# A change to a kernel

A Trainium2 kernel in raw Bass. Each change is traced through the code before it is run; then its result is given, and at the end why.

## The inputs

From the reference program:

~~~python
D_MODEL = 1024
BATCH = 1
SEQ = 256
DEPTH = 2
MLA_HEADS = 6
MLA_Q_RANK = 384
MLA_KV_RANK = 256
MLA_NOPE = 64
MLA_ROPE = 32
MLA_QK = MLA_NOPE + MLA_ROPE
MLA_V = 64
DIFF_HEADS = 4
DIFF_QK = 64
DIFF_V = 2 * DIFF_QK
GQA_HEADS = 6
GQA_KV_HEADS = 2
GQA_GROUP = GQA_HEADS // GQA_KV_HEADS
GQA_DIM = 64
GRID_W = 64
Q_BLOCK = 128
ROPE_THETA = 10000.0
EPS = 1e-6
FFN_HIDDEN = -(-(8 * D_MODEL) // (3 * 256)) * 256
IN_SIZES = [
    MLA_Q_RANK, MLA_KV_RANK, MLA_ROPE,
    DIFF_HEADS * 2 * DIFF_QK, DIFF_HEADS * 2 * DIFF_QK, DIFF_HEADS * DIFF_V,
    GQA_HEADS * GQA_DIM, GQA_KV_HEADS * GQA_DIM, GQA_KV_HEADS * GQA_DIM,
]
IN_WIDTH = sum(IN_SIZES)
IN_OFFSETS = [int(v) for v in np.cumsum(IN_SIZES)[:-1]]
MIX_WIDTH = MLA_HEADS * MLA_V + DIFF_HEADS * DIFF_V + GQA_HEADS * GQA_DIM
POOL_GROUPS = 4
POOL_WINDOWS = (2, 4, 8, 16)
POOL_WIDTH = 3 * D_MODEL // 8
POOL_GROUP_DIM = POOL_WIDTH // POOL_GROUPS
CONV_WIDTH = 3 * D_MODEL // 8
HEAD_DIM = 64
CONV_K = 3
def setup_inputs(seed=0):
    out = dict(first_inputs(seed))
    for name, value in second_inputs(seed + 1).items():
        if name != "x":
            out[name + "_2"] = value
    return out
def setup_inputs(seed=0):
    import zlib
    import numpy as np
    out = dict(_drawn_inputs(seed))
    spreads = {}
    factors = {'mla_q_norm': 8.0,
     'mla_kv_norm': 8.0,
     'mla_q_gain': 8.0,
     'mla_k_gain': 8.0,
     'diff_q_gain': 2.79,
     'diff_out_gain': 2.895,
     'gqa_q_gain': 8.0,
     'gqa_k_gain': 8.0,
     'norm_mix_pre_2': 3.499,
     'norm_mix_post_2': 5.174,
     'pool_scale_2': 4.071,
     'norm_mem_pre_2': 5.235,
     'norm_mem_post_2': 5.22,
     'norm_memkv_2': 3.581,
     'norm_ffn_pre_2': 3.696,
     'norm_ffn_post_2': 5.362}
    for name, (base, spread) in spreads.items():
        noise = np.random.default_rng([zlib.crc32(name.encode()), seed]).standard_normal(out[name].shape)
        drawn = base * np.exp(spread * noise) if base else spread * noise
        out[name] = __import__('jax').numpy.asarray(drawn.astype(out[name].dtype))
    for name, factor in factors.items():
        out[name] = (out[name] * factor).astype(out[name].dtype)
    return out
~~~

## The kernel

This version passes the check below. Parts that the changes do not touch are left out, as marked.

~~~python
import math
from contextlib import ExitStack
import numpy as np
import concourse.bass as bass
from concourse import mybir
F32 = mybir.dt.float32
F32R = mybir.dt.float32r
I32 = mybir.dt.int32
ALU = mybir.AluOpType
ACT = mybir.ActivationFunctionType
AX = mybir.AxisListType
P = 128
DM = 1024
T = 256
QT = T // P
DEPTH = 2
KD = DM // P
EPS = 1e-6
PAIR = 2 * T
MLA_H, MLA_QR, MLA_KVR, NOPE, ROPE, MLA_V = 6, 384, 256, 64, 32, 64
MLA_QK = NOPE + ROPE
DIF_H, DIF_D = 4, 64
# ... lines 23 to 42 left out
DH, DHD = 4, 64
AW = NG * DH * DHD
ROT = DHD // 4
MEM_H, MEM_D = 4, DM // 8
# ... lines 47 to 51 left out
CHUNK = 12 * P
RAW = 5
SPLIT = 4
BANKS = 3
# ... lines 56 to 107 left out
    at, n = {}, 0
    for k, a in cols.items():
        at[k] = (n, n + a.shape[1])
        n += a.shape[1]
    return at, np.ascontiguousarray(np.concatenate(list(cols.values()), 1))
class Stream:
    def __init__(self):
        self.blocks, self.used = [], []
    def add(self, source, row, rows, cols):
        width = sum(n for _, n in cols)
        if not self.used or self.used[-1] + width > CHUNK:
            self.used.append(0)
        place = (len(self.used) - 1, self.used[-1], rows, width)
        self.used[-1] += width
        self.blocks.append((source, row, cols, place))
        return place
# ... lines 124 to 128 left out
        for source, row, cols, (c, o, rows, width) in self.blocks:
# ... lines 130 to 135 left out
    def __init__(self, name, stream, source, operand, cols, rows, feature=True):
        self.name, self.operand, self.feature = name, operand, feature
        self.tiles = [[(k,) + stream.add(source, r, n, c) for k, (r, n) in enumerate(rows)] for c in cols]
def even(k, n=P):
    return [(i * n, n) for i in range(k)]
def first_jobs(stream):
    jobs = {}
    def job(name, *a, **k):
        jobs[name] = Job(name, stream, *a, **k)
    def cols(first, tiles, w=P):
# ... lines 146 to 175 left out
def second_jobs(stream):
    jobs = {}
    def job(name, *a, **k):
        jobs[name] = Job(name, stream, *a, **k)
    def cols(first, tiles, w=P):
# ... lines 181 to 232 left out
    at, n = {}, 0
    for name, c in gain_columns(block):
        at[name] = n
# ... lines 236 to 238 left out
    at, n = gain_places(block)
# ... lines 240 to 259 left out
class Signals:
    def __init__(self, ctx, nc, known, before=None, layers=1):
        self.ctx, self.nc, self.known, self.before, self.layers = ctx, nc, known or {}, before, layers
        self.sems = before.sems if before else {}
        self.marks, self.credit, self.last, self.writing = {}, {}, {}, None
    def sem(self, what):
        if what not in self.sems:
            self.sems[what] = self.ctx.enter_context(self.nc.semaphore(what))
        return self.sems[what]
    def mark(self, what, key=0):
        keys = self.marks.setdefault(what, [])
        assert key not in keys, (what, key)
        keys.append(key)
        self.last[self.writing] = what, key
        return self.sem(what), 1
    def own(self, layer):
        return self.at(layer, *self.last[self.writing])
    def previous(self, layer, what):
        return self.sem(what), layer * len(self.known.get(what, "?")) + self.start(what)
    def start(self, what):
        n = self.credit.get(what, 0)
        if self.before:
            n += self.before.start(what) + self.before.layers * len(self.before.known.get(what, ()))
        return n
# ... lines 284 to 289 stand in the diff
        return self.sem(what), layer * total + (last + 1 - total) + self.start(what)
def transformer(nc, known, stream_a, jobs_a, stream_b, jobs_b, const_at,
                x_in, mem_in, pos_in, w_a, w_b, gains_a, gains_b, consts, out):
# ... lines 293 to 299 stand in the diff
        end = (nc.sbuf_usable_end - base) // 4
        cursor = [0]
        def place(name, cols, dt=F32, at=None):
            cols = (cols,) if isinstance(cols, int) else cols
            n = math.prod(cols)
            if at is None:
# ... lines 306 to 319 left out
        whi = [place(f"weights_hi{i}", CHUNK, F32R) for i in range(SPLIT)]
        wlo = [place(f"weights_lo{i}", CHUNK, F32R) for i in range(SPLIT)]
        X = place("x", (KD, T))
        Y = place("y", (KD, T))
# ... lines 324 to 326 left out
        ROOT = place("root", PAIR)
        RSTD = place("rstd", PAIR)
        T1 = place("t1", PAIR)
        T2 = place("t2", PAIR)
        ROW = place("row", 64)
# ... lines 332 to 342 left out
        ident, ones, blocks = const("ident"), const("ones"), const("blocks")
# ... lines 344 to 351 left out
        QK = a1.place("qk", (24, T))
        DV = a1.place("dif_v", (QT, DIF_H * DIF_V))
        GV = a1.place("gqa_v", (QT, GQA_KV * GQA_D))
# ... lines 355 to 375 left out
        VB = b1.place("v_b", (QT, AW))
# ... lines 377 to 382 left out
        PB = b1.place("probs_b", (NG, QT, P))
# ... lines 384 to 386 left out
        PIN = place("pool_in", (NP_, PAD + T), F32, yat)
# ... lines 388 to 403 left out
        MK = b2.place("mem_k", (MEM_H, T))
        MVB = b2.place("mem_v", (QT, MW))
        MQ = b2.place("mem_q", (MEM_H, T))
# ... lines 407 to 415 left out
        bank = [ctx.enter_context(nc.psum_tensor(f"bank{i}", [P, PAIR], F32)) for i in range(BANKS)]
        score_bank = [ctx.enter_context(nc.psum_tensor(f"scores{i}", [P, PAIR], F32)) for i in range(2)]
# ... lines 418 to 422 left out
        arrived = {0: [ctx.enter_context(nc.semaphore(f"a_arrived{i}")) for i in range(RAW)],
                   1: [ctx.enter_context(nc.semaphore(f"b_arrived{i}")) for i in range(RAW)]}
# ... lines 425 to 429 left out
        class Plan:
# ... lines 431 to 435 left out
            def bank(self, name):
                return bank[self.uses[name] % BANKS]
            def last_chunk(self, name):
                return self.jobs[name].tiles[-1][-1][1]
        def split_hi(pl, act, l, upto):
            s = pl.s
            while pl.hi_next < min(upto + 1, pl.stream.chunks):
# ... lines 443 to 445 left out
                if c < SPLIT:
                    act.wait_ge(*s.last_user(l, "split_free", c, SPLIT))
                else:
                    act.wait_ge(*s.at(l, "split_free", c - SPLIT))
                nc.scalar.activation(whi[c % SPLIT][:, 0:n], raw[c % RAW][:, 0:n], ACT.Copy).then_inc(*s.mark("weights_hi", c))
                pl.hi_next += 1
        def split_lo(pl, dve, l, upto):
            s = pl.s
            while pl.lo_next < min(upto + 1, pl.stream.chunks):
# ... lines 455 to 457 left out
                nc.vector.tensor_tensor(wlo[c % SPLIT][:, 0:n], raw[c % RAW][:, 0:n],
                                        whi[c % SPLIT][:, 0:n].bitcast(F32), ALU.subtract).then_inc(*s.mark("raw_free", c))
                pl.lo_next += 1
        def start_use(pl, pe, l, name):
            n = pl.uses[name]
            assert n == pl.next_use, (name, n, pl.next_use)
            pl.next_use += 1
            if n >= BANKS:
                pe.wait_ge(*pl.s.at(l, *pl.freed[n - BANKS]))
            return bank[n % BANKS]
        def free_split(pl, ins):
# ... lines 469 to 474 stand in the diff
            hi, lo, ready = pl.operands[job.operand]
            first = True
            for t, tile in enumerate(job.tiles):
                for k, (slot, c, o, rows, width) in enumerate(tile):
                    if c != pl.chunk_at:
                        pe.wait_ge(*s.at(l, "raw_free", c))
                        pl.chunk_at = c
                    if (job.operand, slot) not in pl.ready:
                        pe.wait_ge(*s.at(l, *ready(slot)))
# ... lines 484 to 486 left out
                    if job.feature:
                        dst = ps[0:width, t * T:(t + 1) * T]
# ... lines 489 to 493 left out
                    else:
                        for m in range(QT):
                            dst = ps[:, m * width:(m + 1) * width]
# ... lines 497 to 502 left out
                    if o + width == pl.stream.used[c]:
                        pl.unfreed = c
                        if tile is not job.tiles[-1] or not last_k:
                            free_split(pl, ins)
            ins.then_inc(*s.mark("filled", name))
        def load_root_table(tag):
            n = 52 + ("n1", "n2", "n3", "mem", "p1", "p2", "p3", "latent").index(tag)
            nc.scalar.activation(ROW[:, n:n + 1], eps_col, ACT.Sqrt)
        def scalar_norm(pl, act, l, tag, src, ready):
            s = pl.s
# ... lines 513 to 519 stand in the diff
            nc.scalar.activation(ROOT[:, 0:T], pl.bank(f"{tag}_sum")[:, 0:T], ACT.Sqrt, scale=1.0 / DM, bias=eps_col)\
              .then_inc(*s.mark("norm_root", tag))
        def squares_of(tag):
            return MSQ if tag == "mem" else SQ
        def tensor_norm(pl, pe, l, tag):
            s = pl.s
            branch = {"p1": "out", "p2": "mo", "p3": "down"}.get(tag)
            ps = start_use(pl, pe, l, f"{tag}_sum")
            for k in range(KD):
# ... lines 529 to 533 left out
                ins = nc.tensor.matmul(ps[:, 0:T], ones, squares_of(tag)[:, k, :], start=(k == 0), stop=(k == KD - 1))
            ins.then_inc(*s.mark("filled", f"{tag}_sum"))
        def vector_rstd(pl, dve, l, tag, n=T):
            s = pl.s
            dve.wait_ge(*s.own(l))
            dve.wait_ge(*s.at(l, "norm_root", tag))
            nc.vector.reciprocal(RSTD[:, 0:n], ROOT[:, 0:n]).then_inc(*s.mark("norm_rstd", tag))
            dve.wait_ge(*s.at(l, "norm_rstd", tag))
# ... lines 542 to 555 stand in the diff
            for k in range(KD):
                act.wait_ge(*s.at(l, "norm_n", (tag, k)))
                nc.scalar.activation(hi[:, k, :], src[:, k, :], ACT.Copy).then_inc(*s.mark("norm_hi", (tag, k)))
        eps_col = ROW[:, 63:64]
        class Heads:
# ... lines 561 to 589 left out
        def tensor_values(pl, pe, l, h, u):
            s, un = pl.s, h.units[u]
            pe.wait_ge(*s.at(l, "head_probs_t", u))
            o, rows = un["out"]
# ... lines 594 to 606 left out
        def vector_weights(pl, dve, l, h, n):
# ... lines 608 to 618 left out
            else:
# ... lines 620 to 622 left out
                for m in range(QT):
                    ins = nc.vector.scalar_tensor_tensor(out=pr[:, m, :], in0=pr[:, m, :], scalar=ROW[:, r + 4 + m:r + 5 + m],
# ... lines 625 to 649 left out
        NLAM = ROW[:, 32:33]
        ga, _ = gain_places(0)
        def gain_a(name, k=0):
            return LA[:, ga[name] + k:ga[name] + k + 1]
# ... lines 654 to 657 left out
        order_a = [("norm", "n1")]
        for j in plain:
            order_a.append(("job", j))
        order_a += [("job", "dq0"), ("job", "dq1"), ("latent", 0), ("turn", "dq0"), ("job", "dk0"), ("turn", "dq1"),
                    ("job", "dk1"), ("turn", "dk0"), ("job", "g0"), ("turn", "dk1"), ("job", "g1"), ("turn", "g0"),
                    ("job", "dv0"), ("turn", "g1"), ("job", "dv1"), ("job", "gv")]
        late = [f"uq{i}" for i in range(3)] + [f"uk{i}" for i in range(3)] + ["uv0", "uv1"]
        prev = None
        for j in late:
            order_a.append(("job", j))
# ... lines 668 to 674 stand in the diff
            order_a += [("job", f"gate{i}"), ("job", f"up{i}")]
        order_a += [("job", f"down{i}") for i in range(4)]
        def free_a(name):
            if name in ("cq0", "cq1", "ckv"):
                return ("latent_sq", name)
# ... lines 680 to 692 left out
        uses_a = []
        for kind, name in order_a:
            if kind == "norm":
                uses_a.append((f"{name}_sum", ("norm_root", name)))
            elif kind == "job":
                uses_a.append((name, free_a(name)))
            elif kind == "latent":
# ... lines 700 to 708 stand in the diff
            "ckv": (MH[:, 3:5, :], ML[:, 3:5, :], lambda k: ("latent_lo", 3 + k)),
            "mix": (MH, ML, lambda k: ("dif_lo", k // 2) if k < DIF_H else ("mix_lo", k)),
            "h": (HH, HL, lambda k: ("hidden_lo", k))})
        def dif_head(h):
            return {"qk": [(QK[c * 64:(c + 1) * 64, h, :], QK[c * 64:(c + 1) * 64, 4 + h, :]) for c in range(2)],
                    "v": lambda kt: DV[:, kt, h * DIF_V:(h + 1) * DIF_V], "out": (h, slice(0, P)),
                    "ready": [("values", "dv1"), ("qk_rope", "dk1")]}
# ... lines 716 to 721 left out
        def mla_head(h):
            half = h % 2
            return {"qk": [(QK[0:MLA_QK, 12 + h, :], QK[0:MLA_QK, 18 + h, :])],
                    "v": lambda kt: MV[:, kt, h * MLA_V:(h + 1) * MLA_V],
                    "out": (7 + h // 2, slice(half * 64, half * 64 + 64)), "first": half == 0,
                    "ready": [("values", "uv1"), ("qk_rope", "uk2")]}
        KS = a1.place("gqa_keys", (2, T))
        heads_a = Heads("a", [dif_head(h) for h in range(4)] + [gqa_head(h) for h in range(6)] + [mla_head(h) for h in range(6)],
                        PA, PTA, turn_bank[0], mix_bank, lambda o: ("dif_sq", o) if o < DIF_H else ("mix_lo", o))
        def rope_scale(name):
            return {"dq": DIF_D ** -0.5, "uq": MLA_QK ** -0.5}.get(name[:2], GQA_D ** -0.5 if name[0] == "g" else 1.0)
        def tensor_a(pe, l):
            A.writing = "tensor"
# ... lines 735 to 746 stand in the diff
                    ps = start_use(pl, pe, l, "latent_sum")
                    for a, b in ((0, 3), (3, 5)):
                        for k in range(a, b):
                            pe.wait_ge(*s.at(l, "latent_sq", ("cq0", "cq0", "cq1", "ckv", "ckv")[k]))
                            ins = nc.tensor.matmul(ps[:, (a // 3) * T:(a // 3 + 1) * T], ones, Y[:, k, :], start=(k == a), stop=(k == b - 1))
                    ins.then_inc(*s.mark("filled", "latent_sum"))
                elif kind == "turn":
                    _, at, fam, rows = next(q for q in qk_jobs if q[0] == name)
# ... lines 755 to 759 left out
                    nc.tensor.matmul(ps[0:rows, :], lhs[0:rows, 0:rows], sq_of(at)[0:rows, :],
                                     start=True, stop=True).then_inc(*s.mark("filled", f"{name}_sum"))
                    ps = start_use(pl, pe, l, f"{name}_turn")
                    nc.tensor.matmul(ps[0:rows, :], const_a("turn_" + fam)[0:rows, 0:rows],
                                     QK[0:rows, at:at + 2, :].rearrange("p a n -> p (a n)"),
                                     start=True, stop=True).then_inc(*s.mark("filled", f"{name}_turn"))
                elif kind == "attention":
# ... lines 767 to 771 left out
                    for i in range(n):
# ... lines 773 to 780 left out
                        if i == 13:
                            for j in range(2):
                                ps = start_use(pl, pe, l, f"dif_sum{j}")
                                pe.wait_ge(*s.at(l, "dif_sq", 2 * j + 1))
                                nc.tensor.matmul(ps[:, :], ones, SQ[:, 2 * j:2 * j + 2, :].rearrange("p a n -> p (a n)"),
                                                 start=True, stop=True).then_inc(*s.mark("filled", f"dif_sum{j}"))
                    tensor_values(pl, pe, l, h, pend)
            free_split(pl, pe.drain())
# ... lines 789 to 792 left out
        def out_a_hi(pl, act, l, u):
            s, h = pl.s, heads_a
            o, rows = h.units[u]["out"]
            ps = h.outs[o % 2]
            if u < 4:
                act.wait_ge(*s.at(l, "head_heads", u))
                nc.scalar.activation(Y[:, u, :], ps[:, 0:T], ACT.Copy, scale=DOUT).then_inc(*s.mark("dif_raw", u))
                nc.scalar.activation(SQ[:, u, :], ps[:, 0:T], ACT.Square).then_inc(*s.mark("dif_sq", u))
            elif u % 2 == 1:
                act.wait_ge(*s.at(l, "head_heads", u))
                if o == 4:
                    act.wait_ge(*s.at(l, "filled", "uv1"))
                nc.scalar.activation(MH[:, o, :], ps[:, 0:T], ACT.Copy).then_inc(*s.mark("mix_hi", o))
        def out_a_lo(pl, dve, l, u):
# ... lines 807 to 809 left out
            if u >= DIF_H and u % 2 == 1:
                dve.wait_ge(*s.at(l, "mix_hi", o))
                nc.vector.tensor_tensor(ML[:, o, :], ps[:, 0:T], MH[:, o, :].bitcast(F32), ALU.subtract)\
                  .then_inc(*s.mark("mix_lo", o))
        DOUT = ROW[:, 34:35]
        def scalar_a(act, l):
            A.writing = "scalar"
            pl, s = plan_a, A
            pl.hi_next = 0
# ... lines 819 to 832 stand in the diff
                    if name in ("cq0", "cq1", "ckv"):
                        a, b = {"cq0": (0, 2), "cq1": (2, 3), "ckv": (3, 5)}[name]
                        src = ps[:, 0:(b - a) * T].rearrange("p (a n) -> p a n", n=T)
                        act.wait_ge(*s.at(l, "filled", name))
                        if name == "cq0":
                            act.wait_ge(*s.at(l, "norm_lo", ("n1", KD - 1)))
                        nc.scalar.activation(CC[:, a:b, :], src, ACT.Copy).then_inc(*s.mark("latent_raw", name))
                        nc.scalar.activation(Y[:, a:b, :], src, ACT.Square).then_inc(*s.mark("latent_sq", name))
                    elif name == "kr":
                        act.wait_ge(*s.at(l, "filled", name))
                        src = ps[NOPE:MLA_QK, 0:T].rearrange("p (a n) -> p a n", a=1)
                        nc.scalar.activation(QK[NOPE:MLA_QK, 18:24, :], src.to_broadcast([ROPE, 6, T]), ACT.Copy,
                                             scale=gain_a("mla_k_gain")[NOPE:MLA_QK, :]).then_inc(*s.mark("kr_raw"))
                        nc.scalar.activation(KRQ[NOPE:MLA_QK, :, :], src.to_broadcast([ROPE, 2, T]), ACT.Square).then_inc(*s.mark("kr_sq"))
                    elif name in [q[0] for q in qk_jobs]:
                        _, at, fam, rows = next(q for q in qk_jobs if q[0] == name)
                        act.wait_ge(*s.at(l, "filled", name))
                        i = [q[0] for q in qk_jobs].index(name)
                        if i >= 2:
                            act.wait_ge(*s.at(l, "filled", f"{qk_jobs[i - 2][0]}_sum"))
# ... lines 853 to 858 left out
                        for t, g in parts:
                            dst = QK[0:rr, at:at + 2, :] if t is None else QK[0:rr, at + t, :]
                            src = two(ps[0:rr, :]) if t is None else ps[0:rr, t * T:(t + 1) * T]
# ... lines 862 to 867 left out
                    elif name.startswith("gate"):
                        act.wait_ge(*s.at(l, "filled", name))
# ... lines 870 to 886 left out
                elif kind == "turn":
                    _, at, fam, rows = next(q for q in qk_jobs if q[0] == name)
# ... lines 889 to 894 left out
                elif kind == "attention":
# ... lines 896 to 899 left out
                    for i in range(n):
# ... lines 901 to 906 left out
                        if i == 13:
                            for j in range(2):
                                act.wait_ge(*s.at(l, "filled", f"dif_sum{j}"))
# ... lines 910 to 913 left out
                            for j in range(2):
                                act.wait_ge(*s.at(l, "dif_n", j))
                                act.wait_ge(*s.at(l, "filled", "uv1"))
                                nc.scalar.activation(MH[:, 2 * j:2 * j + 2, :], Y[:, 2 * j:2 * j + 2, :], ACT.Copy).then_inc(*s.mark("dif_hi", j))
# ... lines 918 to 923 left out
        def vector_a(dve, l):
            A.writing = "vector"
            pl, s = plan_a, A
            pl.lo_next = 0
            dve.wait_ge(*s.previous(l, "x_new"))
            nc.vector.tensor_copy(LA[:, :], GA[:, bass.ds(l, 1), :].rearrange("p a n -> p (a n)")).then_inc(*s.mark("gains"))
            dve.wait_ge(*s.at(l, "gains"))
# ... lines 931 to 940 stand in the diff
                    vector_norm_out(pl, dve, l, name, X, lambda k, g="attn_norm" if name == "n1" else "ffn_norm": gain_a(g, k), XL, XH)
                elif kind == "job":
                    split_lo(pl, dve, l, pl.last_chunk(name) + 2)
                    ps = pl.bank(name)
                    if name in ("dv0", "dv1", "gv", "uv0", "uv1"):
                        dst = {"dv0": DV[:, :, 0:T], "dv1": DV[:, :, T:2 * T], "gv": GV[:, :, :],
                               "uv0": MV[:, :, 0:T], "uv1": MV[:, :, T:MLA_H * MLA_V]}[name]
                        w = {"gv": P, "uv1": P}.get(name, T)
                        dve.wait_ge(*s.at(l, "filled", name))
                        nc.vector.tensor_copy(dst, ps[:, 0:2 * w].rearrange("p (m n) -> p m n", m=2)).then_inc(*s.mark("values", name))
                    elif name[0] == "o" or name.startswith("down"):
                        i = int(name[-1])
                        dve.wait_ge(*s.at(l, "filled", name))
                        nc.vector.tensor_tensor(X[:, 2 * i:2 * i + 2, :], X[:, 2 * i:2 * i + 2, :], two(ps[:, :]), ALU.add)\
                          .then_inc(*s.mark("x_new", name))
                    elif name.startswith("up"):
                        i = int(name[2:])
                        dve.wait_ge(*s.at(l, "tanh", i))
                        nc.vector.scalar_tensor_tensor(out=hid(i), in0=two(TG[:, :]), scalar=1.0, in1=two(pl.bank(f"gate{i}")[:, :]),
                                                       op0=ALU.add, op1=ALU.mult).then_inc(*s.mark("gated", f"gate{i}"))
                        dve.wait_ge(*s.at(l, "filled", name))
                        dve.wait_ge(*s.at(l, "gated", f"gate{i}"))
                        nc.vector.scalar_tensor_tensor(out=hid(i), in0=two(ps[:, :]), scalar=0.5, in1=hid(i),
                                                       op0=ALU.mult, op1=ALU.mult).then_inc(*s.mark("hidden", i))
# ... lines 965 to 968 left out
                elif kind == "latent":
                    vector_rstd(pl, dve, l, "latent", PAIR)
                    for k in range(5):
                        g = gain_a("mla_q_norm", k) if k < 3 else gain_a("mla_kv_norm", k - 3)
                        r = RSTD[:, 0:T] if k < 3 else RSTD[:, T:PAIR]
                        dve.wait_ge(*s.at(l, "latent_raw", ("cq0", "cq0", "cq1", "ckv", "ckv")[k]))
# ... lines 975 to 980 left out
                elif kind == "turn":
                    _, at, fam, rows = next(q for q in qk_jobs if q[0] == name)
# ... lines 983 to 1096 left out
        for kind, name in order_b:
# ... lines 1098 to 1142 left out
        def tensor_dil_values(pe, l, i):
# ... lines 1144 to 1151 left out
            rows = slice((h % 2) * DHD, (h % 2 + 1) * DHD)
# ... lines 1153 to 1159 left out
        def vector_dil(dve, l, i):
# ... lines 1161 to 1167 left out
            for g0, gn in ((0, 2), (2, 1)):
                src = score_bank[g0 // 2][:, 0:gn * kts * P].rearrange("p (g n) -> p g n", g=gn)
                dst = PB[:, g0:g0 + gn, 0:kts, :].rearrange("p g k n -> p g (k n)")
                mk = mask[:, g0:g0 + gn, QT - kts:QT, :].rearrange("p g k n -> p g (k n)")
                ins = nc.vector.scalar_tensor_tensor(out=dst, in0=src, scalar=DHD ** -0.5, in1=mk, op0=ALU.mult, op1=ALU.add)
# ... lines 1173 to 1176 left out
        def scalar_dil_exp(act, l, i):
# ... lines 1178 to 1181 left out
            nc.scalar.activation(p, p, ACT.Exp, bias=ROW[:, 0:1], accum_out=ROW[:, 1:2]).then_inc(*s.mark("dil_exp", i))
        def vector_dil_weights(dve, l, i):
# ... lines 1184 to 1186 left out
            nc.vector.reciprocal(ROW[:, 2:3], ROW[:, 1:2]).then_inc(*s.mark("dil_recip", i))
            dve.wait_ge(*s.at(l, "dil_recip", i))
            p = PB[:, :, 0:kts, :].rearrange("p g k n -> p g (k n)")
            nc.vector.tensor_scalar(p, p, ROW[:, 2:3], None, ALU.mult).then_inc(*s.mark("dil_weights", i))
# ... lines 1191 to 1197 left out
                c = min(4, n - 4 * b)
                ins = nc.scalar.activation(PTB[:, 4 * b:4 * b + c, :], turn_bank[b][:, 0:c * P].rearrange("p (c n) -> p c n", n=P), ACT.Copy)
            ins.then_inc(*s.mark("dil_probs_t", i))
        def dil_phase(i):
            return (i if i < 8 else None, i - 1 if 1 <= i < 9 else None, i - 2 if 2 <= i < 10 else None)
# ... lines 1203 to 1208 stand in the diff
            pl.next_use, pl.chunk_at, pl.ready, pl.unfreed = 0, None, set(), None
# ... lines 1210 to 1215 stand in the diff
                    at = qk_at(name)
                    pe.wait_ge(*s.at(l, "qk_raw", name))
                    ps = start_use(pl, pe, l, f"{name}_turn")
                    nc.tensor.matmul(ps[:, :], const_b("turn_dil"), QKB[:, at:at + 2, :].rearrange("p a n -> p (a n)"),
                                     start=True, stop=True).then_inc(*s.mark("filled", f"{name}_turn"))
# ... lines 1221 to 1239 left out
            free_split(pl, pe.drain())
        def scalar_y(pl, act, l, name, sq_tag):
            s = pl.s
            i = int(name[-1])
            act.wait_ge(*s.at(l, "filled", name))
            ps = two(pl.bank(name)[:, :])
            nc.scalar.activation(Y[:, 2 * i:2 * i + 2, :], ps, ACT.Copy).then_inc(*s.mark("y_raw", name))
# ... lines 1247 to 1252 left out
        def vector_memo(dve, l, u):
            s = B
            dve.wait_ge(*s.at(l, "memo_hi", u))
            nc.vector.tensor_tensor(OML[:, u, :], mix_bank[u % 2][:, 0:T], OMH[:, u, :].bitcast(F32), ALU.subtract)\
              .then_inc(*s.mark("memo_lo", u))
        def scalar_b(act, l):
            B.writing = "scalar"
            pl, s = plan_b, B
            pl.hi_next = 0
# ... lines 1262 to 1269 stand in the diff
                    elif name == "n2":
                        scalar_norm(pl, act, l, name, X, lambda k: ("x_new", ("p1", k // 2)))
                    else:
                        scalar_norm(pl, act, l, name, X, lambda k: ("x_new", ("p2", k // 2)))
                    scalar_norm_out(pl, act, l, name, MNH if name == "mem" else XH)
                elif kind == "post":
                    scalar_norm(pl, act, l, name, Y, None)
                elif kind == "job":
                    split_hi(pl, act, l, pl.last_chunk(name) + 2)
                    ps = pl.bank(name)
                    if name in QK_B:
                        at = qk_at(name)
                        act.wait_ge(*s.at(l, "filled", name))
                        nc.scalar.activation(QKB[:, at:at + 2, :], two(ps[:, :]), ACT.Copy).then_inc(*s.mark("qk_raw", name))
                    elif name in ("a0", "a1"):
                        g = 2 * int(name[1])
                        act.wait_ge(*s.at(l, "filled", name))
# ... lines 1287 to 1289 left out
                    elif name in ("bx01", "bxb2", "bb01"):
                        act.wait_ge(*s.at(l, "filled", name))
# ... lines 1292 to 1298 left out
                    elif name.startswith("pool"):
                        j = int(name[4:])
                        act.wait_ge(*s.at(l, "filled", name))
                        act.wait_ge(*s.at(l, "filled", "pool1"))
# ... lines 1303 to 1322 left out
                    elif name.startswith("mk") or name.startswith("mq"):
                        i = int(name[2])
                        act.wait_ge(*s.at(l, "filled", name))
                        dst, sc = (MK, 1.0) if name[1] == "k" else (MQ, MEM_D ** -0.5)
# ... lines 1327 to 1381 left out
        def vector_b(dve, l):
# ... lines 1383 to 1386 left out
            nc.vector.tensor_copy(LB[:, :], GB[:, bass.ds(l, 1), :].rearrange("p a n -> p (a n)")).then_inc(*s.mark("gains"))
            dve.wait_ge(*s.at(l, "gains"))
            for kind, name in order_b:
# ... lines 1390 to 1400 left out
                elif kind == "job":
                    split_lo(pl, dve, l, pl.last_chunk(name) + 2)
                    ps = pl.bank(name)
                    if free_b(name)[0] == "values":
                        i = int(name[-1])
                        dst = VB if name[0] == "v" else MVB
# ... lines 1407 to 1427 left out
                    elif free_b(name)[0] == "branch":
# ... lines 1429 to 1434 left out
                        dst = T_of(i) if b == 0 else two(ROOT[:, :])
# ... lines 1436 to 1447 left out
                    elif name.startswith("ua"):
                        i = int(name[2:])
                        dve.wait_ge(*s.at(l, "tap2", i))
                        for back in (1, 2):
                            for t in range(2):
                                c = CV2[:, t * T + back:(t + 1) * T]
                                ins = nc.vector.scalar_tensor_tensor(out=c, in0=ps[:, t * T:(t + 1) * T - back],
# ... lines 1455 to 1522 left out
        def vector_pool(dve, l):
            s = B
            dve.wait_ge(*s.at(l, "pool_in", "a1"))
            src, w = PIN, 1
            bufs = [PW, PW2]
            for n in range(NP_):
                dst = bufs[n % 2]
# ... lines 1530 to 1532 left out
                src, w = dst, 2 * w
# ... lines 1534 to 1554 left out
        def _(sp):
# ... lines 1556 to 1560 left out
            for b, s, stream, src in ((0, A, stream_a, w_a), (1, B, stream_b, w_b)):
# ... lines 1562 to 1566 left out
                with sp.Fori(0, DEPTH) as l:
                    for c in range(stream.chunks):
# ... lines 1569 to 1573 left out
                        sp.dma_start(raw[c % RAW][:, 0:n], src[bass.ds(l, 1), c, :, 0:n].rearrange("a p n -> (a p) n"))\
                          .then_inc(arrived[b][c % RAW], 16)
            sp.wait_ge(*B.at(DEPTH - 1, "x_new", ("p3", 3)))
            sp.dma_start(out, X[:, :, :]).then_inc(loaded["out"], 16)
            sp.wait_ge(loaded["out"], 16)
        def vector_angles(dve):
# ... lines 1580 to 1583 left out
            nc.vector.tensor_scalar(ANG[:, :], ANG[:, :], const_b("inv_freq"), None, ALU.mult).then_inc(*O.mark("angle", 1))
            dve.wait_ge(*O.at(0, "angle", 1))
            near = 1.5 * 2.0 ** 23
            nc.vector.tensor_scalar(TURNS[:, :], ANG[:, :], 1.0 / (2.0 * PI), None, ALU.mult).then_inc(*O.mark("turns", 0))
            dve.wait_ge(*O.at(0, "turns", 0))
            nc.vector.tensor_scalar(TURNS[:, :], TURNS[:, :], near, None, ALU.add).then_inc(*O.mark("turns", 1))
            dve.wait_ge(*O.at(0, "turns", 1))
            nc.vector.tensor_scalar(TURNS[:, :], TURNS[:, :], -near, None, ALU.add).then_inc(*O.mark("turns", 2))
# ... lines 1592 to 1604 left out
            nc.vector.tensor_scalar(TURNS[:, :], ANG[:, :], -1.0, None, ALU.mult).then_inc(*O.mark("abs", 0))
            dve.wait_ge(*O.at(0, "abs", 0))
            nc.vector.tensor_tensor(TURNS[:, :], TURNS[:, :], ANG[:, :], ALU.max).then_inc(*O.mark("abs", 1))
            dve.wait_ge(*O.at(0, "abs", 1))
            nc.vector.tensor_scalar(TURNS[:, :], TURNS[:, :], -1.0, PI / 2.0, ALU.mult, ALU.add).then_inc(*O.mark("from_top"))
        @block.vector
# ... lines 1611 to 1617 stand in the diff
                vector_a(dve, l)
            vector_angles(dve)
            dve.wait_ge(*O.at(0, "sines"))
            with dve.Fori(0, DEPTH) as l:
                vector_b(dve, l)
# ... lines 1623 to 1636 left out
        def _(pe):
            for n in ("const", "const_a"):
                pe.wait_ge(loaded[n], 16)
            pe.sem_inc(A.sem("split_free"), SPLIT)
# ... lines 1641 to 1646 left out
def kernel(**inputs):
# ... lines 1648 to 1661 left out
    known = None
    for _ in range(2):
        nc = _bacc.Bacc("TRN2", target_bir_lowering=False, num_devices=1)
        args = [nc.dram_tensor(f"in_{n}", v.shape, mybir.dt.from_np(v.dtype), kind="ExternalInput").ap() for n, v in arrays.items()]
        args.append(nc.dram_tensor("out", (P, KD, T), F32, kind="ExternalOutput").ap())
        known = transformer(nc, known, stream_a, jobs_a, stream_b, jobs_b, const_at, *args)
# ... lines 1668 to 1670 left out
~~~

## The check

Each version is built for the chip and then run in the instruction-level simulator with its race detector on. The run must end, and the outputs must be finite and agree with the reference within bounds. A version can fail by a data race, a semaphore race, a deadlock, NaN or inf, wrong values, a read of memory that it has not written, or a refusal by the build. The simulator fills memory that was never written with NaN and refuses most reads of bytes that still belong to an earlier tile.

## Change 1, to the kernel above

~~~diff
--- before.py
+++ after.py
@@ -284,6 +284,9 @@
     def at(self, layer, what, key=0):
         keys = self.known.get(what, [key])
         return self.sem(what), layer * len(keys) + keys.index(key) + 1 + self.start(what)
+    def a_layer_before(self, layer, what, key=0):
+        keys = self.known.get(what, [key])
+        return self.sem(what), (layer - 1) * len(keys) + keys.index(key) + 1 + self.start(what)
     def last_user(self, layer, what, n, ring):
         total = len(self.known.get(what, range(64)))
         last = max(c for c in range(total) if c % ring == n)
@@ -293,7 +296,7 @@
     ctx = ExitStack()
     with ctx:
         A = Signals(ctx, nc, known and known[0], layers=DEPTH)
-        A.credit = {"raw_free": RAW, "split_free": SPLIT, "x_new": 1}
+        A.credit = {"raw_free": RAW, "split_free": SPLIT, "x_new": 2 * KD // 2}
         B = Signals(ctx, nc, known and known[1], before=A, layers=DEPTH)
         O = Signals(ctx, nc, known and known[2])
         base = -(-nc.sbuf_base // 32) * 32
@@ -469,6 +472,36 @@
             if pl.unfreed is not None:
                 ins.then_inc(*pl.s.mark("split_free", pl.unfreed))
                 pl.unfreed = None
+        def first_products(pl, pe, l, name, hi_ready):
+            s, job = pl.s, pl.jobs[name]
+            ps = start_use(pl, pe, l, name)
+            hi, lo, ready = pl.operands[job.operand]
+            steps = [(t, k) + job.tiles[t][k][1:] for t in range(len(job.tiles)) for k in range(KD)]
+            for low in (False, True):
+                for n, (t, k, c, o, rows, width) in enumerate(steps):
+                    dst = ps[0:width, t * T:(t + 1) * T]
+                    if not low:
+                        if c != pl.chunk_at:
+                            pe.wait_ge(*s.at(l, "raw_free", c))
+                            pl.chunk_at = c
+                        if t == 0:
+                            pe.wait_ge(*s.at(l, *hi_ready(k)))
+                        ins = nc.tensor.matmul(dst, wlo[c % SPLIT][0:rows, o:o + width], hi[0:rows, k, :], start=(n == 0), stop=False,
+                                               skip_group_check=True)
+                        free_split(pl, ins)
+                        nc.tensor.matmul(dst, whi[c % SPLIT][0:rows, o:o + width], hi[0:rows, k, :], start=False, stop=False,
+                                         skip_group_check=True)
+                    else:
+                        if t == 0:
+                            pe.wait_ge(*s.at(l, *ready(k)))
+                            pl.ready.add((job.operand, k))
+                        ins = nc.tensor.matmul(dst, whi[c % SPLIT][0:rows, o:o + width], lo[0:rows, k, :], start=False, stop=(k == KD - 1),
+                                               skip_group_check=True)
+                        if n < len(steps) - 1:
+                            free_split(pl, ins)
+                        if o + width == pl.stream.used[c]:
+                            pl.unfreed = c
+            ins.then_inc(*s.mark("filled", name))
         def products(pl, pe, l, name):
             s, job = pl.s, pl.jobs[name]
             ps = start_use(pl, pe, l, name)
@@ -513,7 +546,9 @@
             load_root_table(tag)
             for k in range(0, KD, 2):
                 if ready:
-                    if ready(k):
+                    if tag == "n1":
+                        act.wait_ge(*s.a_layer_before(l, *ready(k)))
+                    elif ready(k):
                         act.wait_ge(*s.at(l, *ready(k)))
                     nc.scalar.activation(squares_of(tag)[:, k:k + 2, :], src[:, k:k + 2, :], ACT.Square).then_inc(*s.mark("norm_sq", (tag, k // 2)))
             act.wait_ge(*s.at(l, "filled", f"{tag}_sum"))
@@ -542,14 +577,13 @@
         def vector_norm_out(pl, dve, l, tag, src, gains, lo, hi):
             s = pl.s
             vector_rstd(pl, dve, l, tag)
-            for k in range(KD + 1):
-                if k < KD:
-                    nc.vector.scalar_tensor_tensor(out=Y[:, k, :], in0=src[:, k, :], scalar=gains(k), in1=RSTD[:, 0:T],
-                                                   op0=ALU.mult, op1=ALU.mult).then_inc(*s.mark("norm_n", (tag, k)))
-                if k >= 1:
-                    dve.wait_ge(*s.at(l, "norm_hi", (tag, k - 1)))
-                    nc.vector.tensor_tensor(lo[:, k - 1, :], Y[:, k - 1, :], hi[:, k - 1, :].bitcast(F32),
-                                            ALU.subtract).then_inc(*s.mark("norm_lo", (tag, k - 1)))
+            for k in range(KD):
+                nc.vector.scalar_tensor_tensor(out=Y[:, k, :], in0=src[:, k, :], scalar=gains(k), in1=RSTD[:, 0:T],
+                                               op0=ALU.mult, op1=ALU.mult).then_inc(*s.mark("norm_n", (tag, k)))
+            for k in range(KD):
+                dve.wait_ge(*s.at(l, "norm_hi", (tag, k)))
+                nc.vector.tensor_tensor(lo[:, k, :], Y[:, k, :], hi[:, k, :].bitcast(F32),
+                                        ALU.subtract).then_inc(*s.mark("norm_lo", (tag, k)))
         def scalar_norm_out(pl, act, l, tag, hi):
             s = pl.s
             src = MR if tag == "mem" else Y
@@ -668,7 +702,7 @@
             if prev and not prev.startswith("uv"):
                 order_a.append(("turn", prev))
             prev = j
-        order_a += [("attention", 0)]
+        order_a += [("lambda", 0), ("attention", 0)]
         order_a += [("job", f"o{i}") for i in range(4)]
         order_a += [("norm", "n2")]
         for i in range(KF // 2):
@@ -700,9 +734,10 @@
                 uses_a.append(("latent_sum", ("norm_root", "latent")))
             elif kind == "turn":
                 uses_a += [(f"{name}_sum", ("qk_root", name)), (f"{name}_turn", ("qk_t2", name))]
+            elif kind == "lambda":
+                uses_a.append(("lam_sum", ("lam_exp", 0)))
             elif kind == "attention":
                 uses_a += [("dif_sum0", ("dif_root", 0)), ("dif_sum1", ("dif_root", 1))]
-        uses_a.insert(0, ("lam_sum", ("lam_exp",)))
         plan_a = Plan(0, A, stream_a, jobs_a, uses_a, {
             "x": (XH, XL, lambda k: ("norm_lo", ("n1", k))), "x2": (XH, XL, lambda k: ("norm_lo", ("n2", k))),
             "cq": (MH, ML, lambda k: ("latent_lo", k)),
@@ -735,12 +770,15 @@
             pl = plan_a
             s = A
             pl.next_use, pl.chunk_at, pl.ready, pl.unfreed = 0, None, set(), None
-            ps = start_use(pl, pe, l, "lam_sum")
-            pe.wait_ge(*s.at(l, "lam_prod"))
-            nc.tensor.matmul(ps[:, 0:2], ones[0:DIF_D, :], ROW[0:DIF_D, 40:42], start=True, stop=True).then_inc(*s.mark("filled", "lam_sum"))
             for kind, name in order_a:
                 if kind == "norm":
                     tensor_norm(pl, pe, l, name)
+                elif kind == "lambda":
+                    ps = start_use(pl, pe, l, "lam_sum")
+                    pe.wait_ge(*s.at(l, "lam_prod"))
+                    nc.tensor.matmul(ps[:, 0:2], ones[0:DIF_D, :], ROW[0:DIF_D, 40:42], start=True, stop=True).then_inc(*s.mark("filled", "lam_sum"))
+                elif kind == "job" and name in ("cq0", "gate0"):
+                    first_products(pl, pe, l, name, lambda k: ("norm_hi", ("n1" if name == "cq0" else "n2", k)))
                 elif kind == "job":
                     products(pl, pe, l, name)
                 elif kind == "latent":
@@ -819,14 +857,15 @@
             for kind, name in order_a:
                 if kind == "norm":
                     if name == "n1":
-                        act.wait_ge(*s.at(l, "filled", "lam_sum"))
-                        nc.scalar.activation(ROW[:, 42:44], pl.bank("lam_sum")[:, 0:2], ACT.Exp).then_inc(*s.mark("lam_exp"))
-                        scalar_norm(pl, act, l, name, X, lambda k: ("gains",))
                         split_hi(pl, act, l, 1)
+                        scalar_norm(pl, act, l, name, X, lambda k: ("x_new", f"down{k // 2}"))
                     else:
                         scalar_norm(pl, act, l, name, X, lambda k: ("x_new", f"o{k // 2}"))
                     scalar_norm_out(pl, act, l, name, XH)
                     continue
+                if kind == "lambda":
+                    act.wait_ge(*s.at(l, "filled", "lam_sum"))
+                    nc.scalar.activation(ROW[:, 42:44], pl.bank("lam_sum")[:, 0:2], ACT.Exp).then_inc(*s.mark("lam_exp"))
                 if kind == "job":
                     split_hi(pl, act, l, pl.last_chunk(name) + 2)
                     ps = pl.bank(name)
@@ -931,10 +970,11 @@
             nc.vector.tensor_tensor(ROW[:, 40:42], LA[:, ga["diff_lq1"]:ga["diff_lq1"] + 2], LA[:, ga["diff_lk1"]:ga["diff_lk1"] + 2],
                                     ALU.mult).then_inc(*s.mark("lam_prod"))
             nc.vector.tensor_tensor(DOUT, gain_a("diff_out_gain"), gain_a("lambda_rest"), ALU.mult).then_inc(*s.mark("dout"))
-            dve.wait_ge(*s.at(l, "lam_exp"))
-            nc.vector.scalar_tensor_tensor(out=NLAM, in0=ROW[:, 43:44], scalar=gain_a("lambda_init"), in1=ROW[:, 42:43],
-                                           op0=ALU.subtract, op1=ALU.subtract).then_inc(*s.mark("nlam"))
             for kind, name in order_a:
+                if kind == "lambda":
+                    dve.wait_ge(*s.at(l, "lam_exp"))
+                    nc.vector.scalar_tensor_tensor(out=NLAM, in0=ROW[:, 43:44], scalar=gain_a("lambda_init"), in1=ROW[:, 42:43],
+                                                   op0=ALU.subtract, op1=ALU.subtract).then_inc(*s.mark("nlam"))
                 if kind == "norm":
                     if name == "n1":
                         split_lo(pl, dve, l, 1)
@@ -1203,6 +1243,7 @@
         heads_m = Heads("m", [{"qk": [(MQ[:, h, :], MK[:, h, :])], "v": (lambda kt, h=h: MVB[:, kt, h * MEM_D:(h + 1) * MEM_D]),
                                "out": (h, slice(0, P)), "ready": [("values", "mv1"), ("mem_qk", f"mq{h // 2}")]} for h in range(MEM_H)],
                         PM, PTM, turn_bank[0], mix_bank, lambda o: ("memo_lo", o))
+        first_of_b = {"q0": "n1", "mk0": "mem", "mq0": "n2", "ua0": "n3"}
         def tensor_b(pe, l):
             B.writing = "tensor"
             pl, s = plan_b, B
@@ -1210,6 +1251,8 @@
             for kind, name in order_b:
                 if kind in ("norm", "post"):
                     tensor_norm(pl, pe, l, name)
+                elif kind == "job" and name in first_of_b:
+                    first_products(pl, pe, l, name, lambda k: ("norm_hi", (first_of_b[name], k)))
                 elif kind == "job":
                     products(pl, pe, l, name)
                 elif kind == "turn":
@@ -1262,8 +1305,8 @@
             for kind, name in order_b:
                 if kind == "norm":
                     if name == "n1":
-                        scalar_norm(pl, act, l, name, X, lambda k: ("gains",))
                         split_hi(pl, act, l, 1)
+                        scalar_norm(pl, act, l, name, X, lambda k: ("x_new", ("p3", k // 2)))
                     elif name == "mem":
                         act.wait_ge(loaded["mem"], l * 16 + 16)
                         scalar_norm(pl, act, l, name, MR, lambda k: None)
@@ -1611,7 +1654,7 @@
         def _(dve):
             nc.vector.memset(eps_col, EPS).then_inc(*O.mark("eps"))
             dve.sem_inc(A.sem("raw_free"), RAW)
-            dve.sem_inc(A.sem("x_new"), 1)
+            dve.sem_inc(A.sem("x_new"), A.credit["x_new"])
             for n in ("x", "gains_a", "gains_b", "const", "const_a"):
                 dve.wait_ge(loaded[n], 16)
             with dve.Fori(0, DEPTH) as l:
~~~

### Trace

1. The diff, hunk by hunk.
- `a_layer_before`: a target built from `(layer - 1)`.
- `x_new` credit 1 -> `2 * KD // 2` = 8; the vector block's `sem_inc` follows it.
- `first_products`: one PSUM bank per job, all `hi` products first, then all `lo` products.
- `scalar_norm` for n1 waits on the previous layer's `x_new` instead of `gains`.
- `vector_norm_out`: eight Y writes, then eight subtractions.
- `lam_sum` moves from bank use 0 to just before attention, on PE, scalar and vector.
- `split_hi(…, 1)` moves ahead of the n1 norm, in both blocks.
- `cq0`, `gate0`, `q0`, `mk0`, `mq0`, `ua0` go to `first_products`.

2. Semaphore arithmetic for block A. The x_new marks per layer are o0..o3, down0..down3, so 8 keys, with down0 at index 4. Layer 0: -8+5+8 = 5 up to 8 for down3, all met by the 8 credits. Layer 1: 13..16. Real counts are 8 credits, 4 for the o jobs (12), then down0 makes 13. `previous(l)` gives 8 and 16, matching. All `at` targets include `start`, so they shift together. In the first build pass the key list has length 1 and nothing goes negative.

3. The same for B. Its `start` is 8 + 2*8 = 24. With p1, p2, p3 of four keys each, layer 0 targets for p3 are -12+9+24 = 21 up to 24. In A's second layer down0 makes 21 and down3 makes 24. Thus the layer 0 wait lands exactly on the A result that wrote `X[:, 2i:2i+2, :]`, the slice squared. Layer 1 gives 33..36, the p3 values.

4. Does the scalar engine read X in layer 0 after it is loaded? The credit `dve.sem_inc(A.sem("x_new"), A.credit["x_new"])` precedes `dve.wait_ge(loaded[n], 16)`. Formerly `gains` was marked after that wait. Now the x_new wait proves nothing about the load, so the scalar block needs some other wait that covers it, such as one on `loaded["x"]`. Its prologue is in lines 1623 to 1636, left out. The `eps` mark must be waited for there too. This stays an open risk, not a finding.

5. Gains on scalar: `gain_a("mla_k_gain")` is read after `filled` kr, which follows norm_hi, norm_n and the vector's own `dve.wait_ge(*s.at(l, "gains"))`. The removed gains wait is covered there.

6. Bank reuse over the layer edge. `start_use` waits only `if n >= BANKS`. Use 0 was lam_sum, held back by `lam_prod` and so by all downs. Use 0 is now `n1_sum` in bank 0, whose first matmul hangs on norm_sq 0, whose x_new wait names only down0. One of down1..down3 occupies bank 0. Is its vector read finished?

7. The count of uses, taking plain as cq0, cq1, ckv, kr: n1 1, plain 4, nine jobs, latent 1, six turns 12, late 8, six turns 12, lam 1, dif 2, o 4, n2 1, 11 gate/up pairs 22 (2816/128 = 22), down 4: 81. The downs are uses 77..80, in banks 2, 0, 1, 2. So down1 shares bank 0 with n1_sum.

8. No direct wait of PE covers down1's x_new: down3 waits freed[77], which is down0. A second path exists. A down job is 22*2*128 = 5632 columns, about 3.7 chunks of 1536. The vector calls `split_lo(pl, dve, l, pl.last_chunk(name) + 2)` before evacuating that job. At job down1 it reaches only two chunks past down1's end; later chunks of down2 and all late chunks of down3 get `raw_free` at jobs down2 and down3, after down1's add in the vector queue. PE waits `raw_free` for those chunks before down3 ends, thus before n1_sum. The skill's PSUM page says the VectorE queue is strict FIFO, so that increment comes after down1's read. Bank 0 is free. The step-6 suspicion falls on this chunk spacing; only down3 in bank 0 would have exposed it. The A to B edge has the same banks.

9. B layer to layer: x_new of p3 follows norm_root p3, which follows the sum over all of Y, so its banks are drained before n1_sum.

10. `first_products` on cq0: 2 tiles * 8 * 128 = 2048 columns, chunk 0 holding steps 0..11, chunk 1 steps 12..15. Step 0 has `start=True`; step 8 (t=1) writes columns 256..511 with start False. The skill's PSUM page says first_mm clears the bits of the whole 2 KiB bank on the written quadrants, so with width 128 step 8 overwrites and then accumulates. The low pass adds. The product set is the same three terms.

11. Waits: the high pass waits `raw_free` (which follows whi and wlo) and norm_hi k at t=0; t=1 reuses them. The low pass waits `ready(k)`, norm_lo, and enters it in `pl.ready`. `chunk_at` ends at 1, correct for the next job.

12. Split freeing. No chunk is freed while the high pass runs, except one pending from before, on its first matmul. In the low pass step 11 sets unfreed 0, step 12 frees it. On the final step the free is skipped and remains pending, leaving `filled` alone on that instruction. Mark order is still rising.

13. Deadlock over the four slots? gate0 spans at most L, L+1, L+2 where L is o3's last chunk; all were split at job o3 (`last_chunk + 2`), in both engines. Scalar at job gate0 wants at most split_free(L), reached in the low pass, whose norm_lo comes from norm_hi already issued and from vector work before its gate0 job. No cycle. cq0 needs chunks 0 and 1, split at the norm in both engines.

14. Norm out: scalar k waits norm_n k, vector waits norm_hi k before reading Y k. Y's next writer, cq0, waits `norm_lo (n1, 7)`. Ordered.

15. Lambda: lam_sum waits freed[n-3] = uk2_sum by qk_root, earlier in the scalar order; o0 waits `("lam_exp", 0)`, marked with key 0. PE waits lam_prod. NLAM is written before attention's vector work, but its reader's wait lies in left-out lines; it is now closer to the writer than before.

16. SQ is rewritten for n1 early. Its visible last readers, n2_sum and p3_sum, had already filled before scalar went on. SQ's placement is left out.

17. Forecast: a pass is expected. The riskiest new access is n1_sum into the bank of down1, closed by the `raw_free` wait in `products` for down3's late chunks. What remains are the unseen scalar prologue for X and the NLAM wait.

Verdict before the run: it passes the check (chance of passing: 70 in 100).

### Result

The version passed the check.

## Why change 1 passed

A near version deadlocked:

~~~text
DeadlockException: Deadlock detected!
simulate(): machine quiescent with 14 timeline(s) still parked — deadlock:
  Core 0: DVE waits for an instruction of its own.
  The program has branches, so an instruction said to be still to come may never run.
  Core 0: DVE is stuck at I-14910 (FusedRegOps, just before kernel.py:968): x_new (Sem120) is 1 and must be >= 8. DVE I-2245 (TensorTensor, kernel.py:994) would add 1, but comes 331 instructions after this wait, on the same engine; 19 more instructions would add to it.
[cut]
~~~

From that version to this one:

~~~diff
--- before.py
+++ after.py
@@ -1655,5 +1655,5 @@
             nc.vector.memset(eps_col, EPS).then_inc(*O.mark("eps"))
             dve.sem_inc(A.sem("raw_free"), RAW)
-            dve.sem_inc(A.sem("x_new"), 1)
+            dve.sem_inc(A.sem("x_new"), A.credit["x_new"])
             for n in ("x", "gains_a", "gains_b", "const", "const_a"):
                 dve.wait_ge(loaded[n], 16)
~~~

The place that broke in the near version is the bookkeeping of `x_new`. `A.credit = {..., "x_new": 2 * KD // 2}` makes `start("x_new")` 8, so every target counts eight increments that no add produces. The rule comes from the code: a credit folded into wait targets needs the same number of real increments. `dve.sem_inc(A.sem("x_new"), A.credit["x_new"])` supplies them from the same entry.

Eight also keeps the first layer's targets positive and met. Block A marks `x_new` eight times a layer (`o0` to `o3`, `down0` to `down3`). `a_layer_before` for `down0` to `down3` therefore gives 5 to 8 in layer 0, met by credit alone, and 13 to 16 in layer 1, which are the real counts after the first layer's down adds.

The near version differs only in `dve.sem_inc(A.sem("x_new"), 1)`. Its message says `x_new` "is 1 and must be >= 8", with DVE stuck. That matches `dve.wait_ge(*s.previous(l, "x_new"))` at layer 0. The first add, I-2245, stands 331 instructions later on the same engine, so it cannot run. One plus 19 adds is the 8 of A and 12 of B.

The simulator pass leaves behaviour on the chip not run.

The trace in hindsight. Step 2 decided it: it set the targets 5 to 8 and `previous` at 8 against the credits, and step 1 had tied the `sem_inc` to the credit. Step 12 is false for `cq0` in "the free is skipped and remains pending": at n = 15 `cq0` ends 512 columns into chunk 1, which later jobs fill further, so `o + width` is not `pl.stream.used[c]` and nothing is pending there.

Step 4 (scalar's wait on the X load), step 7 (`plain` taken as four jobs, which fixes step 8's banks), step 15 (the NLAM wait) and step 16 (the placement of SQ) rested on left-out lines or a guess. Step 13 tried only `gate0` and `cq0`. The pass of the check, which ran to its end under the race detector, settles the doubts over races and deadlock for the simulator only.

To carry over. When a change raises a semaphore's starting credit so that first-layer waits can name the layer before, check that the real initial increment equals the credit and covers the highest first-layer target, beginning with the engine that waits before its own first add.
